# A change to a kernel

A Trainium2 kernel in raw Bass. Each change is traced through the code before it is run; then its result is given, and at the end why.

## The inputs

From the reference program:

~~~python
D_MODEL = 1024
BATCH = 1
SEQ = 256
DEPTH = 2
N_A = DEPTH // 2
N_B = DEPTH - N_A
GLA_HEADS = 4
GLA_QK = D_MODEL // 2
GLA_V = D_MODEL
GLA_HEAD_K = GLA_QK // GLA_HEADS
GLA_HEAD_V = GLA_V // GLA_HEADS
GATE_RANK = 16
GATE_TAU = 16.0
GLA_CHUNK = 64
GLA_IN = 2 * GLA_QK + 2 * GLA_V + GATE_RANK
SB_HEADS = 16
SB_HEAD_DIM = D_MODEL // SB_HEADS
BLOCK_Q = 128
D_FF = 4 * D_MODEL
DEEPNORM_ALPHA = (2.0 * DEPTH) ** 0.25
DEEPNORM_BETA = (8.0 * DEPTH) ** -0.25
LN_EPS = 1e-5
RMS_EPS = 1e-6
HEAD_DIM = 64
N_FOX_HEADS = D_MODEL // (2 * HEAD_DIM)
N_RET_HEADS = D_MODEL // (2 * HEAD_DIM)
FOX_WIDTH = N_FOX_HEADS * HEAD_DIM
RET_WIDTH = N_RET_HEADS * HEAD_DIM
MIX_WIDTH = FOX_WIDTH + RET_WIDTH
D_FF_2 = -(-8 * D_MODEL // (3 * 128)) * 128
CONV_WIDTH = 3
PLE_DIM = 256
Q_BLOCK = 128
RET_CHUNK = 128
ROPE_BASE = 10000.0
NORM_EPS = 1e-6
GN_EPS = 1e-5
IN_SIZES = (FOX_WIDTH, FOX_WIDTH, FOX_WIDTH, N_FOX_HEADS, RET_WIDTH, RET_WIDTH, RET_WIDTH, RET_WIDTH)
def setup_inputs(seed=0):
    out = dict(first_inputs(seed))
    for name, value in second_inputs(seed + 1).items():
        if name != "x":
            out[name + "_2"] = value
    return out
def setup_inputs(seed=0):
    import zlib
    import numpy as np
    out = dict(_drawn_inputs(seed))
    spreads = {}
    factors = {'gla_b_a': 4.48,
     'gla_norm_g': 8.0,
     'forget_bias_2': 25.52,
     'conv_b_2': 8.0,
     'ple_norm_w_2': 5.037}
    for name, (base, spread) in spreads.items():
        noise = np.random.default_rng([zlib.crc32(name.encode()), seed]).standard_normal(out[name].shape)
        drawn = base * np.exp(spread * noise) if base else spread * noise
        out[name] = __import__('jax').numpy.asarray(drawn.astype(out[name].dtype))
    for name, factor in factors.items():
        out[name] = (out[name] * factor).astype(out[name].dtype)
    return out
~~~

## The kernel

This version passes the check below. Parts that the changes do not touch are left out, as marked.

~~~python
import concourse.bass as bass
from concourse import mybir
from contextlib import ExitStack
import numpy as np
S = 256
D = 1024
NT = D // 128
FF = 4096
FF2 = 2816
DEPTH = 2
CW = 2048
N_UP = FF // 256
# ... lines 13 to 17 left out
GLA_H, SB_H, FOX_H, RET_H = 4, 16, 8, 8
# ... lines 19 to 27 left out
C_IN = [C_B2 + PER_B2 * n for n in range(DEPTH)]
# ... lines 29 to 38 left out
PV = dict(ln_g=0, ln_b=32, b_a=64, gla_g=68, attn_w=70, ffn_w=86, ple_w=102, fin_w=118, conv_w=126,
          conv_b=126 + 6 * FT)
NPV = 126 + 8 * FT
CONST = dict(ident=0, ones=128, blk=384, tri=512, neg=640, perm=768, scan=896, mask=1152, cos=1536, sin=1792, eps=2048)
NCONST = 2050
def build_program(nc, xT, xtok, lnp, wstream, wa1, wa2, wf, fbias, pT, params, consts, decay, out):
# ... lines 45 to 47 left out
    with ctx:
        def sb(name, shape, dt=f32):
            return ctx.enter_context(nc.sbuf_tensor(name, shape, dt))
        def sem(name):
            return ctx.enter_context(nc.semaphore(name))
# ... lines 53 to 55 left out
        hT = sb("hT", [128, NT, S])
        xs = sb("xs", [128, NT, 2, S], f32r)
        xhi, xlo = xs[:, :, 0, :], xs[:, :, 1, :]
# ... lines 59 to 68 left out
        pv = sb("pv", [128, NPV])
# ... lines 70 to 82 left out
        def par(name, i):
            return pv[:, PV[name] + i:PV[name] + i + 1]
# ... lines 85 to 90 left out
        yf, sqf, qf, kf, gf, hf = (flat(t) for t in (y, sq, qT, kT, gT, hT))
        rs = misc[:, 2048:3072]
        rs1 = misc[:, 2048:2304]
        dec = misc[:, 0:2048].rearrange("p (h s) -> p h s", h=RET_H)
        def wide(ap, n):
            return ap.unsqueeze(1).to_broadcast([ap.shape[0], n, ap.shape[1]])
# ... lines 97 to 100 left out
        acc = ctx.enter_context(nc.psum_tensor("acc", [128, NT, S], f32))
# ... lines 102 to 104 left out
        def acc_bank(i):
            return acc[:, 2 * i:2 * i + 2, :].rearrange("p t s -> p (t s)")
        def in_bank(j):
            return j if j < 4 else j % 2
        raw_in = [sem(f"raw_in{i}") for i in range(RAW)]
        hi_made, lo_made = sem("hi_made"), sem("lo_made")
        chunk_used = sem("chunk_used")
        gemm_free = sem("gemm_free")
        const_in, wa1_in, par_in, dec_in, p_in = (sem(n) for n in ("const_in", "wa1_in", "par_in", "dec_in", "p_in"))
        x_in = [sem(f"x_in{q}") for q in range(4)]
        piece_in = [sem(f"piece_in{q}") for q in range(3)] + [raw_in[0]]
        piece_hi, piece_lo = sem("piece_hi"), sem("piece_lo")
        out_made, out_in = sem("out_made"), sem("out_in")
        acc_zero, acc_done, out_done = sem("acc_zero"), sem("acc_done"), sem("out_done")
        xh_made, x_made, h_made = sem("xh_made"), sem("x_made"), sem("h_made")
        y_made, mean_done, yc_made = sem("y_made"), sem("mean_done"), sem("yc_made")
        sq_made, var_done, rs_made = (sem(n) for n in ("sq_made", "var_done", "rs_made"))
        hid_cross, hid_sq, hid_hi, hid_lo = (sem(n) for n in ("hid_cross", "hid_sq", "hid_hi", "hid_lo"))
        a_cross, a_sum, g_cross, g_sum = (sem(n) for n in ("a_cross", "a_sum", "g_cross", "g_sum"))
        a_copied, conv_step, conv_made, gelu_made = (sem(n) for n in ("a_copied", "conv_step", "conv_made", "gelu_made"))
        prod_made, prod_hi, prod_lo = sem("prod_made"), sem("prod_hi"), sem("prod_lo")
        p_hi, p_lo, sig_made = sem("p_hi"), sem("p_lo"), sem("sig_made")
        wf_made, r_col_done, r_col_copied = sem("wf_made"), sem("r_col_done"), sem("r_col_copied")
        silu_made, sq_summed = sem("silu_made"), sem("sq_summed")
# ... lines 129 to 135 stand in the diff
             "a1_done", "a1_copied", "gate_done", "ln", "cum", "exp", "kend", "dec", "attd", "attc", "attm",
             "ktd", "ktc", "ud", "st", "od", "sq", "var", "rs"))
        s_z, s_abs, s_ln, s_sp, s_L, s_lw, s_w, s_wm, s_o = (sem("sb_" + n) for n in ("z", "abs", "ln", "sp", "L", "lw", "w", "wm", "o"))
        f_log, f_logit, f_ln, f_cum, f_z, f_mx, f_e, f_p, f_td, f_tc, f_o = (
            sem("fox_" + n) for n in ("log", "logit", "lnf", "cum", "z", "mx", "e", "p", "td", "tc", "o"))
        r_rot, r_rdy, r_s, r_m, r_o, r_c, r_mean, r_yc, r_sq, r_var, r_rs = (
            sem("ret_" + n) for n in ("rot", "rdy", "s", "m", "o", "c", "mean", "yc", "sq", "var", "rs"))
        def tok(t, half):
            return slice(t * D + half * 512, t * D + half * 512 + 512)
        def ln_bank(n, t, half):
            return acc_bank(2 * t + half) if n % 2 else bank(2 * t + half)
        def turn_bank(n, t, half):
# ... lines 148 to 153 stand in the diff
            return slice(q * 512, q * 512 + 512)
        def sb_bank(h):
            return acc_bank(2 + h % 2) if h // 2 % 3 == 0 else bank((h - 2) % 6)
        class Own:
            def __init__(self, eng, s):
                self.eng, self.s, self.n = eng, s, 0
            def mark(self, ins):
                self.n += 1
                ins.then_inc(self.s, 1)
# ... lines 163 to 165 left out
            def sync(self, ins):
                self.need(self.mark(ins))
        block = ctx.enter_context(nc.Block())
        @block.sync
        def _(sp):
            for q in range(4):
                sp.dma_start(pair(hT, q), xT[:, 2 * q:2 * q + 2, :]).then_inc(x_in[q], 16)
# ... lines 173 to 190 left out
        def split_hi(act, c, m=0, per=RAW):
# ... lines 192 to 196 left out
            act.copy(whi[:, c % SPLIT, :], raw[:, c % RAW, :]).then_inc(hi_made, 1)
# ... lines 198 to 203 left out
            dve.tensor_tensor(wlo[:, c % SPLIT, :], raw[:, c % RAW, :], whi[:, c % SPLIT, :].bitcast(f32),
                              ALU.subtract).then_inc(lo_made, 1)
        @block.tensor
        def _(pe):
            def three(o, l1, l2, r1, r2, start, stop, **kw):
# ... lines 209 to 221 stand in the diff
                            mm = three(outs[t], wh[:, w], wl[:, w], xhi[:, k, :], xlo[:, k, :], k == 0 and t == 0,
                                       k == NT - 1, skip_group_check=True)
                    mm.then_inc(chunk_used, 1)
                    return
                for t in range(2):
                    for k in range(NT):
                        if tokens_out:
                            tok, w = slice(t * 128, t * 128 + 128), slice(k * 256, k * 256 + 256)
                            mm = three(outs[t], xhi[:, k, tok], xlo[:, k, tok], wh[:, w], wl[:, w], k == 0, k == NT - 1)
                        else:
                            w = slice(k * 256 + t * 128, k * 256 + t * 128 + 128)
                            mm = three(outs[t], wh[:, w], wl[:, w], xhi[:, k, :], xlo[:, k, :], k == 0, k == NT - 1)
                mm.then_inc(chunk_used, 1)
            def first_gemm():
                for q in range(4):
                    pe.wait_ge(*((piece_lo, q + 1) if q < 3 else (lo_made, 1)))
                    pe.wait_ge(x_made, q + 1)
                    for k in (2 * q, 2 * q + 1):
                        for t in range(2):
                            w = slice(k * 256 + t * 128, k * 256 + t * 128 + 128)
                            mm = three(bank(0)[:, t * 256:t * 256 + 256], whi[:, 0, w], wlo[:, 0, w], xhi[:, k, :],
                                       xlo[:, k, :], k == 0 and t == 0, k == NT - 1, skip_group_check=True)
                mm.then_inc(chunk_used, 1)
            def wide_gemm(c, b, x_need=None, mc=0):
                pe.wait_ge(lo_made, mc + (c + 1))
                wh, wl = whi[:, c % SPLIT, :], wlo[:, c % SPLIT, :]
                order = ([(k, t) for k in range(NT) for t in range(2)] if x_need is not None else
                         [(k, t) for t in range(2) for k in range(NT)])
                for k, t in order:
                    if x_need is not None and k % 2 == 0 and t == 0:
                        pe.wait_ge(x_made, 4 * x_need + k // 2 + 1)
                    w = slice(k * 256 + t * 128, k * 256 + t * 128 + 128)
                    pe.matmul(bank(b + t)[:, 0:256], wl[:, w], xhi[:, k, :], start=k == 0, stop=False,
# ... lines 255 to 258 left out
            def rows_gemm_half(c, X, t):
# ... lines 260 to 263 left out
                for k in range(NT):
                    if k % 4 == 0:
                        pe.wait_ge(x_made, 4 * X + 2 * t + k // 4 + 1)
                    w = slice(k * 256, k * 256 + 256)
                    mm = three(bank(0)[:, t * 256:t * 256 + 256], xhi[:, k, at], xlo[:, k, at], wh[:, w], wl[:, w],
# ... lines 269 to 271 left out
            def wide_half(c, X, t):
# ... lines 273 to 276 left out
                for k in range(NT):
                    if k % 4 == 0:
                        pe.wait_ge(x_made, 4 * X + 2 * t + k // 4 + 1)
                    for f in range(2):
                        w, o = slice(k * 256 + f * 128, k * 256 + f * 128 + 128), two(bank(f))
                        pe.matmul(o[:, 0, at], wl[:, w], xhi[:, k, at], start=t == 0 and k == 0, stop=False,
# ... lines 283 to 287 left out
            def rows_half(n, c, t, half, l1, l2, first, last, ks=range(2)):
                o, wh, wl = ln_bank(n, t, half), whi[:, c % SPLIT, :], wlo[:, c % SPLIT, :]
                for k in range(2):
# ... lines 291 to 294 left out
                    mm = pe.matmul(o, l2[:, k, at], wh[:, w], start=False, stop=last and k == 1, skip_group_check=True)
                return mm
            def turn(n, t, src):
                for half in range(2):
                    pe.wait_ge(ln_h, 4 * n + 2 * t + half + 1)
                    for f in range(4):
                        at = t * D + half * 512 + f * 128
                        mm = pe.transpose(turn_bank(n, t, half)[:, f * 128:f * 128 + 128], src[:, at:at + 128], ident)
                    mm.then_inc(ln_T, 1)
            def last_two(n, a, b, src, early):
# ... lines 305 to 308 left out
                for half in range(2):
                    rows_half(n, cb, 0, half, *xb, False, True).then_inc(ln_acc, 1)
# ... lines 311 to 313 left out
                rows_half(n, cb, 1, 0, *xb, False, True).then_inc(ln_acc, 1)
# ... lines 315 to 320 left out
            def rows_product(n, c0, X, before_second, order, early):
                def x_of(j):
                    return xhi[:, 2 * j:2 * j + 2, :], xlo[:, 2 * j:2 * j + 2, :]
                for j in range(2):
                    pe.wait_ge(lo_made, c0 + j + 1)
                    pe.wait_ge(x_made, 4 * X + j + 1)
# ... lines 327 to 333 left out
                pe.wait_ge(x_made, 4 * X + 3)
# ... lines 335 to 337 left out
                pe.wait_ge(x_made, 4 * X + 4)
# ... lines 339 to 359 left out
            def ple_projection(c, L):
                pe.wait_ge(lo_made, c + 1)
                pe.wait_ge(p_lo, L + 1)
                for j in range(4):
                    pe.wait_ge(y_made, 4 * (2 + 3 * L) + j + 1)
# ... lines 365 to 370 left out
            def product_by_rows(c0, X, before_high, after_first):
                for j in range(4):
                    c = c0 + j
                    pe.wait_ge(lo_made, c + 1)
                    pe.wait_ge(x_made, 4 * X + j + 1)
# ... lines 376 to 389 left out
            def wide_product(c, n, free, x_need, tokens, between, second_half=False, wait_last=True):
# ... lines 391 to 491 left out
            for t in range(2):
                tok = slice(t * 128, t * 128 + 128)
                for h in range(GLA_H):
                    mm = pe.matmul(ring[:, 2 + t, h * 128:h * 128 + 128], kT[:, h, tok], qT[:, h, tok],
# ... lines 496 to 498 left out
            keT = two(yf[:, 0:1024])
# ... lines 500 to 521 left out
            for h in range(GLA_H):
                for e in range(2):
                    ec = h * 256 + e * 128
                    for t in range(2):
                        pe.matmul(acc[:, 2 * h + e, t * 128:t * 128 + 128], v[:, t, ec:ec + 128],
                                  attm[:, t, h * 128:h * 128 + 128], start=True, stop=False, skip_group_check=True)
                        for n in (2 * t, 2 * t + 1):
                            if n:
                                sc = (n - 1) * 1024 + ec
                                mm = pe.matmul(acc[:, 2 * h + e, n * 64:n * 64 + 64], misc[:, sc:sc + 128],
# ... lines 532 to 538 left out
            mlp(0, 2, hf, lambda: rows_gemm_half(C_SB_IN, 3, 0))
# ... lines 540 to 547 left out
            def sb_sums(h):
                b, L = sb_bank(h), yf[:, (h % 4) * 384:(h % 4) * 384 + 384]
# ... lines 550 to 553 left out
            def sb_values(p):
                if p >= 4:
                    pe.wait_ge(x_made, 4 * 4 + p // 2 - 1)
# ... lines 557 to 577 left out
                pe.wait_ge(s_w, SB_H)
            pe.wait_ge(s_w, SB_H - 4)
            rows_product(2, C_SB_O, 4, last_values, (1, 0), lambda: wide_half(C_MLP[1], 5, 0))
            mlp(1, 5, yf, None)
            for L in range(DEPTH):
                X = 6 + 4 * L
# ... lines 584 to 589 stand in the diff
                    mm.then_inc(f_log, 1)
                def scale_column():
                    pe.wait_ge(rs_made, 3 * L + 1)
                    for t in range(2):
                        mm = pe.matmul(acc[:, 4, t:t + 1], rs1[:, t * 128:t * 128 + 128], ident[:, 0:1],
                                       start=(t == 0), stop=True, skip_group_check=True)
                    mm.then_inc(r_col_done, 1)
                def rotate(n):
# ... lines 598 to 602 left out
                    for t in range(4, NT):
                        mm = pe.matmul(acc[:, t, :], perm, (kT if n else qT)[:, t, :], start=(t % 2 == 0),
# ... lines 605 to 635 left out
                        pe.transpose(b[:, 256:384], P[:, 256:384], ident).then_inc(f_td, 1)
                def fox_values(p):
                    if p == 0:
                        pe.wait_ge(gemm_free, FREE[f"in{L}"] + 6)
                    pe.wait_ge(f_tc, FOX_H * L + 2 * p + 2)
                    value_pair(p, p * 128, sqf[:, 768:1152], sqf[:, 1152:1536]).then_inc(f_o, 2)
# ... lines 642 to 648 stand in the diff
                        squares_sum(3 * L, acc[:, 7, :])
                    if j == 3:
                        scale_column()
                    if j >= 6 and j % 2 == 0:
                        fox_values((j - 6) // 2)
# ... lines 654 to 674 left out
                for j in range(2):
                    pe.wait_ge(r_c, 2 * L + j + 1)
                    pe.matmul(acc_bank(2 + j), blk, yf[:, 1024 + j * 512:1536 + j * 512], start=True,
# ... lines 678 to 683 left out
                product_by_rows(C_OUT[L], X + 1, None, variances)
                ffn(L, X + 2)
                ple_projection(C_PROJ[L], L)
                for j in range(4):
                    if j == 3:
                        pe.wait_ge(rs_made, 3 * L + 3)
                    gemm(C_GATE[L] + j, j, X + 3 if j == 0 else None)
# ... lines 691 to 694 left out
        def _(act):
            own = Own(act, act_own)
            act.dma_start(wa1_sb[:, :, :], wa1).then_inc(wa1_in, 16)
            def x_high(X, src, waits):
                for j in range(4):
                    act.wait_ge(*waits(j))
                    act.copy(pair(xhi, j), src(j)).then_inc(xh_made, 1)
            def from_h(X):
                return lambda j: (h_made, H_OF[X] + j + 1)
            def squares(n, src, made, base):
                for j in range(4):
                    act.wait_ge(made, base + j + 1)
                    act.activation(pair(sq, j), pair(src, j), ACT.Square).then_inc(sq_made, 1)
            def power(r, psum, scale, eps):
                own.sync(act.activation(r, psum, ACT.Ln, bias=eps_col[eps], scale=scale))
                return act.activation(r, r, ACT.Exp, scale=-0.5)
# ... lines 711 to 717 stand in the diff
                    own.sync(act.activation(gf[:, 0:1024], yf[:, t * D:t * D + D], ACT.Square, bias=st[:, 2:3],
# ... lines 719 to 742 stand in the diff
                act.wait_ge(y_made, 4 * n + j + 1)
                for t in (2 * j, 2 * j + 1):
                    ins = act.activation(xhi[:, t, :], hT[:, t, :], ACT.Copy, scale=par(w, i0 + t))
                ins.then_inc(xh_made, 1)
            def squares_of_h(n):
                squares(n, hT, y_made, 4 * n)
            def evacuate(c, n, dest, between):
                for j in range(n):
                    split_hi(act, c + j + AHEAD)
                    act.wait_ge(chunk_used, c + j + 1)
                    d, func, scale = dest(j)
                    if func is None:
                        act.copy(d, two(bank(j % 4))).then_inc(gemm_free, 1)
# ... lines 756 to 764 left out
            def mlp(n):
                c0, free, h0 = C_MLP[n], FREE[f"mlp{n}"], N_UP * n
                def crossed(c, i, m=0):
                    act.wait_ge(chunk_used, m * 12 + (c + 1))
                    act.copy(pair(qT, i % 3), cross_half(2 * (i % 2))).then_inc(hid_cross, 1)
                def high(i, m=0):
                    s = i % 3
                    act.wait_ge(hid_sq, m * 6 + (h0 + i + 1))
                    act.copy(hhi[:, s, :, :], pair(qT, s)).then_inc(hid_hi, 1)
                def step(i, m=0):
# ... lines 775 to 777 left out
                    high(i, m)
# ... lines 779 to 781 left out
                high(0)
# ... lines 783 to 788 left out
            def ffn(L):
                c0, b = C_FFN[L], N_FF * L
                def gelu(i, m=0):
                    s = i % 2
                    act.wait_ge(conv_made, m * 2 + (b + i + 1))
                    act.activation(kf[:, 1024 + s * 512:1536 + s * 512], kf[:, s * 512:s * 512 + 512],
                                   ACT.Gelu).then_inc(gelu_made, 1)
                def a_crossed(c, i, m=0):
                    act.wait_ge(chunk_used, m * RAW + (c + 1))
                    act.copy(two(yf[:, 0:512]), cross_half(0)).then_inc(a_cross, 1)
                def g_crossed(c, i, m=0):
                    act.wait_ge(chunk_used, m * RAW + (c + 1))
                    act.copy(two(yf[:, 512:1024]), cross_half(2)).then_inc(g_cross, 1)
                def high(i, m=0):
                    s = i % 2
                    act.wait_ge(prod_made, m * 2 + (b + i + 1))
                    act.copy(hhi[:, s, :, :], two(gf[:, s * 512:s * 512 + 512])).then_inc(prod_hi, 1)
# ... lines 806 to 811 left out
                high(0)
                with act.Fori(0, (N_FF - 1) // 2) as m:
                    for i in range(1, 3):
# ... lines 815 to 821 left out
                        high(i, m)
# ... lines 823 to 826 left out
            for q in range(4):
                act.wait_ge(x_in[q], 16)
                act.copy(pair(xhi, q), pair(hT, q)).then_inc(xh_made, 1)
                act.wait_ge(piece_in[q], 16)
                act.copy(whi[:, 0, piece(q)], raw[:, 0, piece(q)]).then_inc(piece_hi if q < 3 else hi_made, 1)
# ... lines 832 to 835 left out
            def a1_copy():
                act.wait_ge(a1_done, 1)
                act.copy(a1_sb, acc[0:16, 0, :]).then_inc(a1_copied, 1)
                act.wait_ge(x_made, 4)
                act.dma_start(hf, xtok).then_inc(xt_in, 16)
# ... lines 841 to 849 left out
            def gate_exp():
                act.wait_ge(g_cum, 2)
                act.activation(yf[:, 0:1024], yf[:, 0:1024], ACT.Exp, scale=1 / 16).then_inc(g_exp, 1)
                act.activation(sqf[:, 0:1024], yf[:, 1024:2048], ACT.Exp, scale=1 / 16).then_inc(g_exp, 1)
                act.activation(sqf[:, 1024:2048], yf[:, 1024:2048], ACT.Exp, scale=-1 / 16).then_inc(g_exp, 1)
# ... lines 855 to 863 left out
            own.mark(act.copy(yf[:, 0:512], ring[:, 0, :]))
            act.copy(yf[:, 512:1024], ring[:, 1, :]).then_inc(g_ktc, 1)
            for t in range(2):
                act.wait_ge(g_attd, t + 1)
                act.copy(sqf[:, 1024 + t * 512:1536 + t * 512], ring[:, 2 + t, :]).then_inc(g_attc, 1)
            split_hi(act, C_GLA_O + AHEAD)
            def squares_of_o(h):
                act.wait_ge(g_od, h + 1)
                act.activation(pair(kT, h), pair(acc, h), ACT.Square).then_inc(g_sq, 1)
            def inverse_root_of_o(h):
                act.wait_ge(g_var, h + 1)
                power(rs[:, h * 256:h * 256 + 256], bank(2 + h % 2)[:, 0:256], 1 / 256, RMS_EPS).then_inc(g_rs, 1)
            def high_of_o(h):
                act.wait_ge(h_made, H_OF[1] + h + 1)
                act.copy(pair(xhi, h), pair(y, h)).then_inc(xh_made, 1)
# ... lines 879 to 888 left out
            layer_norm(0, 2)
            split_hi(act, C_GLA_O + 3 + AHEAD)
            act.dma_start(misc[:, 0:2048], decay).then_inc(dec_in, 16)
            act.wait_ge(ln_h, 4)
            load_gb(1)
            mlp(0)
            layer_norm(1, 3)
# ... lines 896 to 913 left out
            def sb_out_high(j):
                act.wait_ge(s_o, 4 * j + 4)
                act.copy(pair(xhi, j), pair(acc, j % 2)).then_inc(xh_made, 1)
# ... lines 917 to 932 left out
            sb_out_high(3)
            load_gb(2)
            ahead(C_SB_O, 3)
            layer_norm(2, 5)
            split_hi(act, C_SB_O + 3 + AHEAD)
# ... lines 938 to 953 stand in the diff
                def forget_ln():
                    act.wait_ge(f_logit, L + 1)
                    own.sync(act.activation(cum[:, 0, :], cum[:, 1, :], ACT.Abs, bias=fb_sb[:, L:L + 1]))
                    own.sync(act.activation(cum[:, 0, :], cum[:, 0, :], ACT.Exp, scale=-1.0))
                    act.activation(cum[:, 0, :], cum[:, 0, :], ACT.Ln, bias=1.0).then_inc(f_ln, 1)
                def p_high():
                    act.wait_ge(p_in, 16 * (L + 1))
                    act.copy(hhi[:, 2, :, :], two(gf[:, 1024:1536])).then_inc(p_hi, 1)
                forget_ln()
                for j in (1, 2):
                    split_hi(act, C_IN[L] + j + AHEAD)
                act.wait_ge(r_col_done, L + 1)
                act.copy(r_col[:, :], acc[:, 4, 0:2]).then_inc(r_col_copied, 1)
                for j in (3, 4):
                    split_hi(act, C_IN[L] + j + AHEAD)
                def v_evacuate(j, part):
                    act.wait_ge(chunk_used, C_IN[L] + j + 1)
                    act.wait_ge(gemm_free, FREE[f"in{L}"] + j)
                    act.wait_ge(r_col_copied, L + 1)
                    dest, b = v_part(part), bank(in_bank(j))
                    own.mark(act.activation(dest[:, 0, :], b[:, 0:256], ACT.Copy, scale=r_col[:, 0:1]))
                    act.activation(dest[:, 1, :], b[:, 256:512], ACT.Copy, scale=r_col[:, 1:2]).then_inc(gemm_free, 1)
                for j in range(4, 14):
# ... lines 977 to 979 left out
                    split_hi(act, C_IN[L] + j + 1 + AHEAD)
# ... lines 981 to 987 left out
                    elif i < FOX_H:
                        for h in (i - 1, i):
# ... lines 990 to 992 left out
                            act.copy(sqf[:, 768 + (h % 2) * 384:1152 + (h % 2) * 384],
# ... lines 994 to 1000 left out
                act.wait_ge(chunk_used, C_IN[L] + 14)
                for j in range(2):
                    act.wait_ge(f_o, FOX_H * L + 4 * j + 4)
                    act.copy(pair(xhi, j), pair(acc, j)).then_inc(xh_made, 1)
                for j in range(2):
                    act.wait_ge(r_o, RET_H * L + 4 * j + 4)
                    act.copy(pair(y, 2 + j), pair(acc, 2 + j)).then_inc(r_c, 1)
# ... lines 1008 to 1010 left out
                for j in range(2):
                    act.wait_ge(r_var, 2 * L + j + 1)
                    power(rs[:, j * 512:j * 512 + 512], acc_bank(2 + j), 1 / 64, GN_EPS).then_inc(r_rs, 1)
                split_hi(act, C_OUT[L] + 1 + AHEAD)
                for j in range(2):
                    act.wait_ge(h_made, H_OF[X + 1] + j + 1)
                    act.copy(pair(xhi, 2 + j), pair(y, 2 + j)).then_inc(xh_made, 1)
# ... lines 1018 to 1020 left out
                for j in range(4):
                    weighted_high(3 * L + 1, "ffn_w", 8 * L, j)
# ... lines 1023 to 1025 left out
                for j in range(4):
                    weighted_high(3 * L + 2, "ple_w", 8 * L, j)
# ... lines 1028 to 1031 left out
                for j in range(4):
                    if 1 <= j < 3:
                        split_hi(act, C_GATE[L] + j + AHEAD)
                    if j == 3 and L + 1 < DEPTH:
                        act.wait_ge(chunk_used, C_GATE[L] + 4)
                        for i in range(2):
                            weighted_high(3 * L + 3, "attn_w", 8 * L + 8, i)
                    act.wait_ge(z_scaled, 4 * L + j + 1)
                    z = kf[:, j * 512:j * 512 + 512]
                    act.activation(z, z, ACT.Sigmoid).then_inc(sig_made, 1)
                if L + 1 < DEPTH:
                    for j in range(2, 4):
                        weighted_high(3 * L + 3, "attn_w", 8 * L + 8, j)
# ... lines 1045 to 1049 left out
        def _(dve):
            own = Own(dve, dve_own)
            def x_low(X, src, js=range(4)):
                for j in js:
                    dve.wait_ge(xh_made, 4 * X + j + 1)
                    dve.tensor_tensor(pair(xlo, j), src(j), pair(xhi, j).bitcast(f32), ALU.subtract).then_inc(x_made, 1)
            def ahead(c, n):
                for j in range(n):
                    split_lo(dve, c + j + AHEAD)
# ... lines 1059 to 1066 stand in the diff
                    else:
                        dve.wait_ge(ln_acc, 3 * n + 2 * t + half + 1)
                    return own.mark(dve.scalar_tensor_tensor(yf[:, tok(t, half)], hf[:, tok(t, half)], ALPHA,
                                                             ln_bank(n, t, half), ALU.mult, ALU.add,
                                                             accum_out=ln_st[:, t, half:half + 1]))
                def centre(t):
                    st = ln_st[:, t, :]
                    dve.tensor_scalar(st[:, 2:3], st[:, 0:1], st[:, 1:2], -1 / D, ALU.add, ALU.mult).then_inc(ln_mean, 1)
                    dve.wait_ge(ln_mean, 2 * n + t + 1)
                    return [own.mark(dve.scalar_tensor_tensor(hf[:, tok(t, half)], yf[:, tok(t, half)], st[:, 2:3],
                                                              sqf[:, half * 512:half * 512 + 512], ALU.add, ALU.mult))
                            for half in range(2)]
                def normed(t, half, centred):
                    own.need(centred)
                    if half == 0:
                        dve.wait_ge(ln_rs, 2 * n + t + 1)
# ... lines 1083 to 1092 stand in the diff
                dve.wait_ge(gb_in, 16 * (n + 1))
                residual(0, 0)
                own.need(residual(0, 1))
                c = centre(0)
# ... lines 1097 to 1110 stand in the diff
                    for t in (2 * j, 2 * j + 1):
                        ins = dve.scalar_tensor_tensor(xlo[:, t, :], hT[:, t, :], par(w, i0 + t),
                                                       xhi[:, t, :].bitcast(f32), ALU.mult, ALU.subtract)
                    ins.then_inc(x_made, 1)
            def sum_squares(n):
                dve.wait_ge(sq_made, 4 * n + 4)
# ... lines 1117 to 1119 left out
            def final_norm():
                dve.wait_ge(rs_made, 6 + 1)
                for j in range(4):
                    for t in (2 * j, 2 * j + 1):
                        ins = dve.scalar_tensor_tensor(y[:, t, :], hT[:, t, :], par("fin_w", t), rs1, ALU.mult, ALU.mult)
                    ins.then_inc(out_made, 1)
            def mlp(n):
                c0, free, h0 = C_MLP[n], FREE[f"mlp{n}"], N_UP * n
                def hidden(i, m=0):
# ... lines 1129 to 1132 left out
                    dve.scalar_tensor_tensor(pair(qT, s), pair(kT, s), 0.0, pair(kT, s), ALU.max,
                                             ALU.mult).then_inc(hid_sq, 1)
# ... lines 1135 to 1161 left out
            def ffn(L):
# ... lines 1163 to 1165 left out
                def a_part(c, i, m=0):
                    s = i % 2
                    at, half = yf[:, 1024:1536], yf[:, 0:512]
# ... lines 1169 to 1172 left out
                    dve.tensor_tensor(pad[:, :, 2:258], two(at), wide(rs1, 2), ALU.mult).then_inc(a_copied, 1)
                def conv(i, m=0):
                    s = i % 2
                    dve.wait_ge(a_copied, m * 2 + (b + i + 1))
                    for step in range(3):
                        for t in range(2):
                            o = kf[:, s * 512 + t * 256:s * 512 + t * 256 + 256]
                            at = s * 516 + t * 258 + 2 - step
                            tile = m * 4 + (2 * i + t)
                            w = pv[:, bass.ds(tile + (PV["conv_w"] + (3 * L + 2 - step) * FT), 1)]
                            if step == 0:
                                bias = pv[:, bass.ds(tile + (PV["conv_b"] + L * FT), 1)]
                                ins = dve.tensor_scalar(o, qf[:, at:at + 256], w, bias, ALU.mult, ALU.add)
                            else:
                                ins = dve.scalar_tensor_tensor(o, qf[:, at:at + 256], w, o, ALU.mult, ALU.add)
                        ins.then_inc(conv_step if step < 2 else conv_made, 1)
                        if step < 2:
                            dve.wait_ge(conv_step, m * 4 + (2 * (b + i) + step + 1))
                def gated(c, i, m=0):
                    s = i % 2
                    dve.wait_ge(gelu_made, m * 2 + (b + i + 1))
                    a = two(kf[:, 1024 + s * 512:1536 + s * 512])
                    dve.tensor_tensor(a, a, wide(rs1, 2), ALU.mult).then_inc(gelu_scaled, 1)
                    dve.wait_ge(g_cross, m * 2 + (b + i + 1))
                    dve.tensor_tensor(two(yf[:, 1536:2048]), main_half(2), two(yf[:, 512:1024]), ALU.add).then_inc(g_sum, 1)
                    dve.wait_ge(gelu_scaled, m * 2 + (b + i + 1))
                    dve.wait_ge(g_sum, m * 2 + (b + i + 1))
                    dve.tensor_tensor(gf[:, s * 512:s * 512 + 512], kf[:, 1024 + s * 512:1536 + s * 512],
                                      yf[:, 1536:2048], ALU.mult).then_inc(prod_made, 1)
                def low(i, m=0):
                    s = i % 2
                    dve.wait_ge(prod_made, m * 2 + (b + i + 1))
                    dve.wait_ge(prod_hi, m * 2 + (b + i + 1))
                    dve.tensor_tensor(hlo[:, s, :, :], two(gf[:, s * 512:s * 512 + 512]), hhi[:, s, :, :].bitcast(f32),
                                      ALU.subtract).then_inc(prod_lo, 1)
# ... lines 1208 to 1236 left out
            for L in range(DEPTH):
                w = pv[:, PV["attn_w"] + 8 * L:PV["attn_w"] + 8 * L + 8].unsqueeze(2).to_broadcast([128, NT, FOX_H])
                ins = dve.tensor_tensor(wf_sb[:, L, :, :], wf_sb[:, L, :, :], w, ALU.mult)
            ins.then_inc(wf_made, 1)
# ... lines 1241 to 1246 left out
            for h in range(GLA_H):
                s = slice(h * 256, h * 256 + 256)
                last = dve.tensor_tensor_scan(b4[:, s], scanm, yf[:, s], 0.0, ALU.mult, ALU.add)
            last.then_inc(g_cum, 1)
# ... lines 1251 to 1258 left out
            for h in range(GLA_H):
                dve.tensor_tensor(kT[:, 4 + h, :], kT[:, h, :], y[:, h, :], ALU.mult).then_inc(g_kend, 1)
# ... lines 1261 to 1263 left out
            own.mark(dve.scalar_tensor_tensor(qf[:, 0:1024], qf[:, 0:1024], GLA_SCALE, sqf[:, 0:1024], ALU.mult, ALU.mult))
            dve.tensor_tensor(kf[:, 0:1024], kf[:, 0:1024], sqf[:, 1024:2048], ALU.mult).then_inc(g_dec, 1)
            for c in range(7, 12):
                split_lo(dve, c + AHEAD)
            for n in range(3):
                dve.wait_ge(g_ud, n + 1)
                for h in range(GLA_H):
                    u = bank(2 * (n % 2) + h // 2)[:, (h % 2) * 256:(h % 2) * 256 + 256]
                    at = n * 1024 + h * 256
                    if n == 0:
                        ins = dve.tensor_copy(misc[:, at:at + 256], u)
                    else:
                        d = sqf[:, h * 256 + n * 64 + 63:h * 256 + n * 64 + 64]
                        ins = dve.scalar_tensor_tensor(misc[:, at:at + 256], misc[:, at - 1024:at - 768], d, u,
                                                       ALU.mult, ALU.add)
                ins.then_inc(g_st, 1)
                dve.wait_ge(g_st, n + 1)
            split_lo(dve, C_GLA_O + AHEAD)
            for h in range(GLA_H):
                dve.wait_ge(g_rs, h + 1)
                own.sync(dve.tensor_tensor(pair(y, h), pair(acc, h), wide(rs[:, h * 256:h * 256 + 256], 2), ALU.mult))
                for e in range(2):
                    t = 2 * h + e
                    ins = dve.scalar_tensor_tensor(y[:, t, :], y[:, t, :], par("gla_g", e), gT[:, t, :],
                                                   ALU.mult, ALU.mult)
                ins.then_inc(h_made, 1)
# ... lines 1290 to 1294 left out
            dve.wait_ge(x_made, 8)
            layer_norm(0, 2)
            split_lo(dve, C_GLA_O + 3 + AHEAD)
            mlp(0)
            layer_norm(1, 3)
# ... lines 1300 to 1308 left out
            def sb_softplus(h):
# ... lines 1310 to 1313 left out
                dve.scalar_tensor_tensor(yf[:, s:s + 384], sb_bank(h)[:, 0:384], 0.0, a, ALU.max, ALU.add).then_inc(s_sp, 1)
            def sb_out_low(j):
                x_low(4, lambda i: pair(acc, i % 2), [j])
# ... lines 1317 to 1340 left out
                    sb_abs(2 * p + 5)
                if p in (4, 6, 7):
                    sb_out_low((4, 6, 7).index(p))
            sb_out_low(3)
            for j in range(3):
                split_lo(dve, C_SB_O + j + AHEAD)
# ... lines 1347 to 1354 stand in the diff
            for L in range(DEPTH):
                X = 6 + 4 * L
                if L:
                    weighted_low(X, "attn_w", 8 * L, (2, 3))
                    split_lo(dve, C_IN[L] - 1 + AHEAD)
                sum_squares(3 * L)
                split_lo(dve, C_IN[L] + AHEAD)
                dve.wait_ge(rs_made, 3 * L + 1)
                dve.wait_ge(f_log, L + 1)
                dve.tensor_tensor(cum[:, 1, :], acc[0:FOX_H, 0, :], rs1[0:FOX_H, :], ALU.mult).then_inc(f_logit, 1)
                def scaled(j, dest, scale=1.0):
                    dve.wait_ge(chunk_used, C_IN[L] + j + 1)
                    if j in (6, 12):
                        dve.wait_ge(gemm_free, FREE[f"in{L}"] + j)
                    dve.scalar_tensor_tensor(dest, two(bank(in_bank(j))), scale, wide(rs1, 2), ALU.mult,
                                             ALU.mult).then_inc(gemm_free, 1)
                scaled(0, pair(qT, 0), 0.125)
                split_lo(dve, C_IN[L] + 1 + AHEAD)
# ... lines 1373 to 1375 left out
                own.sync(dve.tensor_tensor_scan(cum[:, 2, :], cst[0:FOX_H, CONST["ones"]:CONST["ones"] + S], cum[:, 1, :],
                                                0.0, ALU.mult, ALU.add))
                dve.wait_ge(pick_made, L + 1)
                for a in (0, 64):
                    n = own.mark(dve.tensor_scalar(cum_hl[a:a + FOX_H, :], cum[:, 2, :], -1.0, None, ALU.mult))
                own.need(n)
                for a in (0, 64):
                    ins = dve.scalar_tensor_tensor(cum_hl[a + 32:a + 32 + FOX_H, :], cum[:, 2, :], -1.0,
                                                   cum_hl[0:FOX_H, :].bitcast(f32), ALU.mult, ALU.subtract)
                ins.then_inc(f_cum, 1)
                scaled(1, pair(qT, 1), 0.125)
                for j in (2, 3):
                    split_lo(dve, C_IN[L] + j + AHEAD)
                    scaled(j, pair(kT, j - 2))
                split_lo(dve, C_IN[L] + 4 + AHEAD)
                def rotary(n):
                    t, turned = (kT if n else qT)[:, 4:8, :], gT[:, 0:4, :]
                    dve.wait_ge(r_rot, 2 * L + n + 1)
                    own.mark(dve.tensor_tensor(t, t, wide(cosT, 4), ALU.mult))
                    own.sync(dve.tensor_tensor(turned, acc[:, 4:8, :], wide(sinT, 4), ALU.mult))
                    dve.tensor_tensor(t, t, turned, ALU.add).then_inc(r_rdy, 1)
                for j in range(4, 14):
# ... lines 1398 to 1404 left out
                    if j < 12 and j % 2 == 0:
                        for h in (j - 4, j - 3):
# ... lines 1407 to 1414 left out
                            dve.tensor_scalar(st[:, 2:4], st[:, 0:2], -1.0, None, ALU.mult).then_inc(f_mx, 1)
                    if j < 13:
                        split_lo(dve, C_IN[L] + j + 1 + AHEAD)
                    if j < 12 and j % 2 == 0:
                        for h in (j - 4, j - 3):
# ... lines 1420 to 1422 left out
                            dve.tensor_scalar(P[:, 0:128], P[:, 0:128], st[:, 6:7], None, ALU.mult)
                            dve.tensor_scalar(P[:, 128:384], P[:, 128:384], st[:, 7:8], None, ALU.mult).then_inc(f_p, 1)
# ... lines 1425 to 1431 left out
                for h in range(RET_H):
# ... lines 1433 to 1436 left out
                    dve.tensor_tensor(sqf[:, s:s + 256], b[:, 0:256], dec[:, h, :], ALU.mult)
                    dve.tensor_tensor(sqf[:, s + 256:s + 384], b[:, 256:384], dec[:, h, 0:128],
                                      ALU.mult).then_inc(r_m, 1)
# ... lines 1440 to 1448 left out
                for j in range(2):
# ... lines 1450 to 1453 left out
                    dve.tensor_tensor(t, t, gf[:, j * 512:j * 512 + 512], ALU.mult).then_inc(h_made, 1)
# ... lines 1455 to 1471 left out
                for j in range(4):
# ... lines 1473 to 1477 left out
                    dve.tensor_tensor(pair(kT, j), two(bank(j)), wide(rs1, 2), ALU.mult).then_inc(z_scaled, 1)
# ... lines 1479 to 1485 left out
        def _(pool):
# ... lines 1487 to 1499 left out
            for h in range(SB_H + 2):
# ... lines 1501 to 1504 left out
                if h < SB_H:
                    pool.wait_ge(s_sp, h + 1)
                    strict(yf[:, (h % 4) * 384:(h % 4) * 384 + 384]).then_inc(s_L, 1)
            for L in range(DEPTH):
                pool.wait_ge(chunk_used, C_IN[L] - 5 if L else C_IN[L])
                own.mark(pool.memset(pick.bitcast(f32), 0.0))
                own.sync(pool.memset(cum_hl.bitcast(f32), 0.0))
                for a in (0, 32, 64, 96):
                    r = slice(a, a + FOX_H)
                    ins = pool.tensor_copy(pick[r, :, :], ident[r, r].unsqueeze(2).to_broadcast([FOX_H, FOX_H, 128]))
                    if a == 96:
                        ins.then_inc(pick_made, 1)
# ... lines 1517 to 1604 left out
~~~

## The check

Each version is built for the chip and then run in the instruction-level simulator with its race detector on. The run must end, and the outputs must be finite and agree with the reference within bounds. A version can fail by a data race, a semaphore race, a deadlock, NaN or inf, wrong values, a read of memory that it has not written, or a refusal by the build. The simulator fills memory that was never written with NaN and refuses most reads of bytes that still belong to an earlier tile.

## Change 1, to the kernel above

~~~diff
--- before.py
+++ after.py
@@ -129,7 +129,7 @@
         z_scaled, gelu_scaled = sem("z_scaled"), sem("gelu_scaled")
         pick_made = sem("pick_made")
         xt_in, gb_in = sem("xt_in"), sem("gb_in")
-        ln_acc, ln_mean, ln_rs, ln_h, ln_T = (sem("ln_" + n) for n in ("acc", "mean", "rs", "h", "T"))
+        ln_acc, ln_mean, ln_rs, ln_h, ln_T, ln_w = (sem("ln_" + n) for n in ("acc", "mean", "rs", "h", "T", "w"))
         dve_own, act_own, pool_own = sem("dve_own"), sem("act_own"), sem("pool_own")
         (a1_done, a1_copied, gate_done, g_ln, g_cum, g_exp, g_kend, g_dec, g_attd, g_attc, g_attm, g_ktd, g_ktc,
          g_ud, g_st, g_od, g_sq, g_var, g_rs) = (sem("gla_" + n) for n in (
@@ -148,6 +148,8 @@
             return bank(2 * t + half) if n % 2 else acc_bank(2 * t + half)
         def four(ap):
             return ap.rearrange("p (f s) -> p f s", f=4)
+        def h_weighted(t, half):
+            return four(kf[:, tok(t, half)])
         def x_part(x, t, half):
             return x[:, 4 * half:4 * half + 4, t * 128:t * 128 + 128]
         def piece(q):
@@ -209,13 +211,15 @@
                 pe.matmul(o, l1, r1, start=start, stop=False, **kw)
                 pe.matmul(o, l1, r2, start=False, stop=False, **kw)
                 return pe.matmul(o, l2, r1, start=False, stop=stop, **kw)
-            def gemm(c, b, x_need=None, tokens_out=False, m=0):
+            def gemm(c, b, x_need=None, tokens_out=False, m=0, turned=False):
                 pe.wait_ge(lo_made, m * RAW + (c + 1))
                 wh, wl = whi[:, c % SPLIT, :], wlo[:, c % SPLIT, :]
                 outs = [bank(b)[:, t * 256:t * 256 + 256] for t in range(2)]
                 if x_need is not None:
                     for k in range(NT):
-                        if k % 2 == 0:
+                        if turned and k % 4 == 0:
+                            pe.wait_ge(x_made, 4 * x_need + k // 4 + 3)
+                        if not turned and k % 2 == 0:
                             pe.wait_ge(x_made, 4 * x_need + k // 2 + 1)
                         for t in range(2):
                             w = slice(k * 256 + t * 128, k * 256 + t * 128 + 128)
@@ -584,6 +588,7 @@
                 def forget_logits():
                     if L == 0:
                         pe.wait_ge(wf_made, 1)
+                    pe.wait_ge(y_made, 4 * 3 * L + 4)
                     for k in range(NT):
                         mm = pe.matmul(acc[0:FOX_H, 0, :], wf_sb[:, L, k, :], hT[:, k, :], start=(k == 0),
                                        stop=(k == NT - 1))
@@ -642,7 +647,7 @@
                 for j in range(14):
                     if j >= 4:
                         pe.wait_ge(gemm_free, FREE[f"in{L}"] + (j - 3 if j < 6 else j - 1))
-                    gemm(C_IN[L] + j, in_bank(j), X if j == 0 else None, j in (4, 5, 10, 11))
+                    gemm(C_IN[L] + j, in_bank(j), X if j == 0 else None, j in (4, 5, 10, 11), turned=L == 0)
                     if j == 0:
                         forget_logits()
                     if j == 1:
@@ -711,7 +716,7 @@
             def inverse_root(n, psum, eps):
                 act.wait_ge(var_done, n + 1)
                 power(rs1, psum, 1 / D, eps).then_inc(rs_made, 1)
-            def layer_norm(n, X):
+            def layer_norm(n, X, last=False):
                 def scale(t):
                     act.wait_ge(ln_mean, 2 * n + t + 1)
                     st = ln_st[:, t, :]
@@ -719,24 +724,26 @@
                                             accum_out=st[:, 3:4]))
                     own.sync(act.activation(st[:, 4:5], st[:, 3:4], ACT.Ln, bias=eps_col[LN_EPS], scale=1 / D))
                     act.activation(st[:, 4:5], st[:, 4:5], ACT.Exp, scale=-0.5).then_inc(ln_rs, 1)
-                def high(t):
-                    for half in range(2):
-                        act.wait_ge(ln_T, 4 * n + 2 * t + half + 1)
-                        b = four(turn_bank(n, t, half))
-                        if X is None:
-                            ins = act.copy(x_part(hT, t, half), b)
-                            if t:
-                                ins.then_inc(y_made, 2)
-                        else:
-                            act.copy(x_part(xhi, t, half), b).then_inc(xh_made, 1)
+                def high(t, half):
+                    act.wait_ge(ln_w if last else ln_T, (0 if last else 4 * n) + 2 * t + half + 1)
+                    b = h_weighted(t, half) if last else four(turn_bank(n, t, half))
+                    act.copy(x_part(xhi, t, half), b).then_inc(xh_made, 1)
+                def keep(t, half):
+                    act.wait_ge(ln_T, 4 * n + 2 * t + half + 1)
+                    return act.copy(x_part(hT, t, half), four(turn_bank(n, t, half)))
                 scale(0)
-                if X is not None:
-                    high(0)
+                for half in range(2):
+                    high(0, half)
                 scale(1)
-                if X is None:
+                if last:
                     act.wait_ge(ln_h, 4 * n + 4)
-                    high(0)
-                high(1)
+                    keep(0, 0)
+                for half in range(2):
+                    high(1, half)
+                if last:
+                    keep(0, 1)
+                    keep(1, 0).then_inc(y_made, 2)
+                    keep(1, 1).then_inc(y_made, 2)
             def load_gb(n):
                 act.dma_start(sqf, lnp[n]).then_inc(gb_in, 16)
             def weighted_high(n, w, i0, j):
@@ -938,16 +945,13 @@
             act.wait_ge(ln_h, 12)
             load_gb(3)
             mlp(1)
-            layer_norm(3, None)
+            layer_norm(3, 6, last=True)
             split_hi(act, C_MLP[1] + 2 * N_UP - 1 + AHEAD)
             for L in range(DEPTH):
                 X = 6 + 4 * L
                 if L:
                     act.wait_ge(p_lo, L)
                 act.dma_start(two(gf[:, 1024:1536]), pT[L]).then_inc(p_in, 16)
-                if L == 0:
-                    for j in range(4):
-                        weighted_high(0, "attn_w", 0, j)
                 squares_of_h(3 * L)
                 split_hi(act, C_IN[L] + AHEAD)
                 inverse_root(3 * L, acc[:, 7, :], RMS_EPS)
@@ -1059,8 +1063,8 @@
             def zero_acc(s, n):
                 dve.wait_ge(s, n)
                 dve.memset(acc[:, :, :], 0.0).then_inc(acc_zero, 1)
-            def layer_norm(n, X):
-                dest = yf if X is None else hf
+            def layer_norm(n, X, last=False):
+                dest = yf if last else hf
                 def residual(t, half):
                     if t and half:
                         dve.wait_ge(chunk_used, (C_GLA_O + 4, C_MLP[0] + 2 * N_UP, C_SB_O + 4, C_MLP[1] + 2 * N_UP)[n])
@@ -1083,10 +1087,19 @@
                     dve.scalar_tensor_tensor(dest[:, tok(t, half)], hf[:, tok(t, half)], ln_st[:, t, 4:5],
                                              sqf[:, D + half * 512:D + half * 512 + 512], ALU.mult,
                                              ALU.add).then_inc(ln_h, 1)
-                def low(t, half):
-                    if X is not None:
+                def weighted(t):
+                    for half in range(2):
+                        w = pv[:, PV["attn_w"] + 4 * half:PV["attn_w"] + 4 * half + 4]
+                        dve.wait_ge(ln_T, 4 * n + 2 * t + half + 1)
+                        dve.tensor_tensor(h_weighted(t, half), four(turn_bank(n, t, half)),
+                                          w.unsqueeze(2).to_broadcast([128, 4, 128]), ALU.mult).then_inc(ln_w, 1)
+                def low(t):
+                    if last:
+                        weighted(t)
+                    for half in range(2):
                         dve.wait_ge(xh_made, 4 * X + 2 * t + half + 1)
-                        dve.tensor_tensor(x_part(xlo, t, half), four(turn_bank(n, t, half)),
+                        dve.tensor_tensor(x_part(xlo, t, half),
+                                          h_weighted(t, half) if last else four(turn_bank(n, t, half)),
                                           x_part(xhi, t, half).bitcast(f32), ALU.subtract).then_inc(x_made, 1)
                 if n == 0:
                     dve.wait_ge(xt_in, 16)
@@ -1097,14 +1110,12 @@
                 normed(0, 0, c[0])
                 normed(0, 1, c[1])
                 residual(1, 0)
-                low(0, 0)
-                low(0, 1)
+                low(0)
                 own.need(residual(1, 1))
                 c = centre(1)
                 normed(1, 0, c[0])
                 normed(1, 1, c[1])
-                low(1, 0)
-                low(1, 1)
+                low(1)
             def weighted_low(X, w, i0, js=range(4)):
                 for j in js:
                     dve.wait_ge(xh_made, 4 * X + j + 1)
@@ -1347,8 +1358,7 @@
             layer_norm(2, 5)
             split_lo(dve, C_SB_O + 3 + AHEAD)
             mlp(1)
-            layer_norm(3, None)
-            weighted_low(6, "attn_w", 0)
+            layer_norm(3, 6, last=True)
             split_lo(dve, C_MLP[1] + 2 * N_UP - 1 + AHEAD)
             def add_to_h(j, psum):
                 dve.tensor_tensor(pair(hT, j), pair(hT, j), psum, ALU.add).then_inc(y_made, 1)
~~~

### Trace

1. The diff, in order.
 - A new semaphore `ln_w`. `h_weighted(t, half)` is a 4x128 view of `kf[:, tok(t, half)]`.
 - `gemm` gains `turned`, which changes the `x_made` thresholds.
 - `forget_logits` gains a wait on `y_made`. The input GEMMs pass `turned=L == 0`.
 - ScalarE `layer_norm` gains `last`. `high` is split per half, and `keep` copies `turn_bank` into `hT`.
 - The ScalarE call becomes `layer_norm(3, 6, last=True)`, and `weighted_high(0, ...)` for L=0 goes.
 - VectorE gains `weighted`, `low` works per t, and `weighted_low(6, ...)` goes.

2. Values and shapes. `weighted` multiplies `four(turn_bank)` [128,4,128] by `pv[:, 70+4*half : 74+4*half]` broadcast over 128 columns. Chunk 4*half+f is what `x_part` addresses, so half 1, f=3 takes column 77, the weight of chunk 7. This matches the removed `par(w, i0 + t)` with i0=0. One operand is in PSUM and two are in SBUF, the output fp32, so the PSUM limit of one tensor input is kept. `kf` is `flat(kT)`, 8*256=2048 columns, and `tok(1,1)` ends at 2048. It fits exactly.

3. Is `kf` free? In `mlp(1)` the printed use of `kT` is VectorE's `hidden`, ending in `hid_sq`; the sum into it is in omitted lines. The last hidden product feeds the down products, whose `ln_acc` VectorE waits on before this point, and `weighted(0)` follows those waits on the same queue. The next printed write is `scaled(2, pair(kT, 0))` behind `chunk_used`. That chunk follows `x_made` 28, hence both `kf` readers. No overlap.

4. Does VectorE read `kf` before its own write landed? `low` waits `xh_made >= 24+2t+half+1`. ScalarE's matching `high` waited `ln_w >= 2t+half+1`, attached to the `weighted` write. The same-engine read-after-write is covered through ScalarE, which matters because the Trainium skill's Vector engine page says the drain does not make it safe.

5. Semaphore circle? VectorE runs centre(0), normed(0,0), normed(0,1), residual(1,0), then weighted(0) waiting `ln_T` 13 and 14. TensorE produces those after `ln_h` 13 and 14, already posted. ScalarE, after scale(0), waits `ln_w` 1 and 2, posts `xh_made` 25 and 26, and then scale(1) waits `ln_mean` 8. VectorE's low(0) needs only 25 and 26, then residual(1,1), centre(1), normed(1,*) post `ln_h` 16. ScalarE waits 16 for keep(0,0), then `ln_w` 3, which weighted(1) posts after `ln_T` 15. TensorE does not wait for this `low` before those transposes in the printed parts; lines 315-320 are omitted, and `early` is None. The chain moves.

6. `hT` aliases `hf`. Could `keep` destroy the residual still being read? Every `keep` follows `act.wait_ge(ln_h, 4 * n + 4)` = 16, posted by normed(1,1), the last reader of `hf`. The output goes to `yf` because `dest = yf if last`, and the transposes read `yf`. The early `high(0, half)` calls write `xhi`, not `hT`. Closed by the `ln_h` wait.

7. PSUM collisions, since the Trainium skill's PSUM page makes even two engines' reads of one bank an error. For n=3 the turned banks are 0,1 (t=0) and 2,3 (t=1).
 - weighted(0) reads 0 and 1; keep(0,*) reads them after `ln_h` 16, later on VectorE's in-order queue.
 - keep(0,0) on bank 0 may overlap weighted(1) on banks 2 and 3: different banks.
 - keep(1,0) and keep(1,1) follow high(1,1), which waited `ln_w` 4, so weighted(1,*) is complete.
 - `low` now reads `kf`, so it touches no PSUM bank beside `keep`.

8. Can the first input GEMM write bank 0 while keep(0,0) reads it? With `turned`, k=0 waits `x_made` 24+0+3=27 and k=4 waits 28. Value 27 needs low(1,0), which needs `xh_made` 27 from high(1,0), queued behind keep(0,0) on ScalarE's FIFO. So bank 0 has been read. The tokens of both t for chunks 0 to 3 are ready at 27, for chunks 4 to 7 at 28. Matching.

9. GEMM j=1 writes bank 1, j=2 bank 2, j=3 bank 3. keep(0,1), keep(1,0), keep(1,1) may still be reading when j=0 ends. Between j=0 and j=1 stands `forget_logits`, with `pe.wait_ge(y_made, 4 * 3 * L + 4)` = 4 at L=0. `y_made` becomes 4 only at keep(1,1), the last in ScalarE order. One line thus protects these banks and the `hT` reads of the logits. The j=0 GEMM itself stays in bank 0.

10. `y_made` counts. The two keeps give 2+2=4, the former total. `squares_of_h(0)` waits 1,2,3,4. At 2, keep(0,0) and keep(1,0) have filled chunks 0-3, pairs 0 and 1. At 4, the rest. Squares overwrite `sqf`, whose last normalization read ended at `ln_h` 16. For L=1 the new wait is 16; `4 * n + j + 1` with n=3 is what the attention squares already demand from the last update of layer 0. Reachable before `x_made` for X=10 completes.

11. Removed waits. `weighted_high(0)` and `weighted_low(6)` gave `xh_made` and `x_made` 25 to 28; the new copies give four each under the same numbers. VectorE's later writes to `hT` are behind TensorE chunks issued after the `y_made` wait, so ordering against `keep` and the logits remains. `forget_logits` writes acc bank 0, last read by residual(0,0), long before 27.

12. Is `xhi` overwritten while `mlp(1)` still reads X=5? high(0) now waits through `ln_w` on `ln_T` 13 or 14. Those transposes are behind the down products of token block 0, which depend on the hidden products made from the up-projection GEMMs, and matmuls complete in order. Closed.

13. The forecast is a pass. The riskiest new access is ScalarE's late read of banks 1 to 3 by `keep` against the following input GEMMs. The new `y_made` wait in `forget_logits` closes it, and bank 0 is closed by the threshold 27. Residual doubt lies in omitted lines, such as allocation aliases and the end of `last_two`.

Verdict before the run: it passes the check (chance of passing: 90 in 100).

### Result

The version passed the check.

## Why change 1 passed

A near version failed with a data race:

~~~text
RaceCondition: Single-core race (core 0)
READ(hT) without proper synchronization with prior op WRITE(hT) which is Activation instruction #329, but this READ is only synchronized with Activation instructions through #327.
Prior Instruction I-7440 : ACT TensorCopy out=[dt.float32@hT_set+128:[[2048, 128], [256, 4], [1, 128]]] in=[dt.float32@ring_set+1024:[[2048, 128], [1, 512]]]  update:S[y_made]+=2
Current Instruction I-3321 :  PE Matmult wait:S[wf_made]>=1 out=[dt.float32@acc_set:[[2048, 8], [1, 256]]] in=[dt.float32@hT_set:[[2048, 128], [1, 256]], dt.float32@wf_sb_set:[[128, 128], [1, 8]]] start_tensor_calc=True stop_tensor_calc=False tile_size=(128, 32) tile_position=(0, 0) 
~~~

From that version to this one:

~~~diff
--- before.py
+++ after.py
@@ -589,4 +589,5 @@
                     if L == 0:
                         pe.wait_ge(wf_made, 1)
+                    pe.wait_ge(y_made, 4 * 3 * L + 4)
                     for k in range(NT):
                         mm = pe.matmul(acc[0:FOX_H, 0, :], wf_sb[:, L, k, :], hT[:, k, :], start=(k == 0),
~~~

The new form finishes the GEMM operand before `hT` exists. ScalarE issues `high(1, half)` first and then `keep(0, 1)`, `keep(1, 0)`, `keep(1, 1)`. Beside `lo_made` for its weights, the first input GEMM waits only for `x_made` 27 and 28, which prove `high(1, 1)` done, not the three copies behind it. `forget_logits` comes next on TensorE and reads `hT[:, k, :]`. What holds it is `pe.wait_ge(y_made, 4 * 3 * L + 4)`: at L=0 the value 4 arrives only with `keep(1, 1)`.

The near version lacks exactly that line. Its message names the writer: an ACT copy from `ring_set+1024`, which is bank 2, to `hT_set+128`, with `S[y_made]+=2`. That is `keep(1, 0)`. The reader is the first logits matmul, waiting only on `wf_made`. "Through #327" against #329 fits `high(1, 1)`, `keep(0, 1)`, `keep(1, 0)` in queue order (likely).

The deciding rule, from the message and the code, is that a cross-engine read needs a wait that covers the writer's own completion, and an increment from an earlier instruction on that engine does not. The same wait also orders the `keep` reads of banks 1 to 3 before GEMMs j=1 to 3; no run shows those pairs racing (not run).

On a chip. No chip run of this version is shown, and a pass in the simulator leaves that open.

The trace in hindsight. The forecast was right. Step 9 decided it: it found the `y_made` wait of 4 and tied it to both the logits' `hT` reads and banks 1 to 3. The near run confirms the `hT` half. Step 13 ranks the bank reads as the riskiest access, while the message reports the `hT` read; both close on the same line. Recounted: `x_made` 27 and 28, `ln_T` 13 to 16, `ln_h` 16, `ln_mean` 8, `y_made` 2+2=4, and 16 at L=1. Steps 3, 5 and 12 rest partly on left-out lines: the sum into `kT`, the end of `last_two`, and the order of transposes behind the down products. The pass settles these doubts for the simulator.

To carry over. When a change makes a GEMM operand directly and defers the copy that fills the underlying tensor, check every later reader of that tensor, and the next writers of the copy's source banks, for a wait that covers the deferred copy's own completion.
